# A change to a kernel

A Trainium2 kernel in Tile. Each change is traced through the code before it is run; then its result is given, and at the end why.

## The reference

~~~python
import math
import jax, jax.numpy as jnp
from jax import lax
import numpy as np
D_MODEL = 2048
BATCH = 1
SEQ = 256
DEPTH = 2
N_MIXERS = 2
N_CONV_LAYERS = (DEPTH + 1) // 2
N_SB_LAYERS = DEPTH // 2
N_HEADS = 16
HEAD_DIM = D_MODEL // N_HEADS
CONV_WIDTH = 31
FFN_CONV_WIDTH = 3
D_FF = 5632
BLOCK_Q = 128
RMS_EPS = 1e-6
LN_EPS = 1e-5
kernel_name = "hybrid_conformer_stickbreaking_convffn_adaln"
def rms_norm(x, g):
    xf = x.astype(jnp.float32)
    y = xf * lax.rsqrt(jnp.mean(xf * xf, axis=-1, keepdims=True) + RMS_EPS)
    return (y * g.astype(jnp.float32)).astype(x.dtype)
def layer_norm(x, g, b):
    xf = x.astype(jnp.float32)
    mu = jnp.mean(xf, axis=-1, keepdims=True)
    var = jnp.mean(jnp.square(xf - mu), axis=-1, keepdims=True)
    y = (xf - mu) * lax.rsqrt(var + LN_EPS)
    return (y * g.astype(jnp.float32) + b.astype(jnp.float32)).astype(x.dtype)
def ada_ln(c, w, b):
    mod = jax.nn.silu(c) @ w + b
    shift, scale, gate = jnp.split(mod, 3, axis=-1)
    return shift[:, None, :], scale[:, None, :], gate[:, None, :]
def causal_depthwise_conv(x, w, b):
    width, ch = w.shape
    y = lax.conv_general_dilated(
        x, w[:, None, :].astype(x.dtype), window_strides=(1,),
        padding=[(width - 1, 0)], dimension_numbers=('NWC', 'WIO', 'NWC'),
        feature_group_count=ch)
    return y + b
def conformer_conv_module(h, pw1_w, pw1_b, dw_w, dw_b, ln_g, ln_b, pw2_w, pw2_b):
    u = h @ pw1_w + pw1_b
    val, gt = jnp.split(u, 2, axis=-1)
    u = val * jax.nn.sigmoid(gt)
    u = causal_depthwise_conv(u, dw_w, dw_b)
    u = jax.nn.silu(layer_norm(u, ln_g, ln_b))
    return u @ pw2_w + pw2_b
def stick_breaking_attention(q, k, v):
    bsz, nh, t_len, dh = q.shape
    n_blk = t_len // BLOCK_Q
    scale = 1.0 / math.sqrt(dh)
    qb = q.reshape(bsz, nh, n_blk, BLOCK_Q, dh).transpose(2, 0, 1, 3, 4)
    kpos = jnp.arange(t_len)
    def one_block(args):
        qi, blk = args
        z = jnp.einsum('bhqd,bhkd->bhqk', qi, k).astype(jnp.float32) * scale
        qpos = blk * BLOCK_Q + jnp.arange(BLOCK_Q)
        mask = kpos[None, :] < qpos[:, None]
        log_beta = jax.nn.log_sigmoid(z)
        log_keep = jnp.where(mask, jax.nn.log_sigmoid(-z), 0.0)
        after = lax.cumsum(log_keep, axis=3, reverse=True) - log_keep
        a = jnp.where(mask, jnp.exp(log_beta + after), 0.0)
        return jnp.einsum('bhqk,bhkd->bhqd', a.astype(v.dtype), v)
    out = lax.map(one_block, (qb, jnp.arange(n_blk)))
    return out.transpose(1, 2, 0, 3, 4).reshape(bsz, nh, t_len, dh)
def stick_breaking_mixer(h, qkv_w, o_w):
    bsz, t_len, d = h.shape
    qkv = (h @ qkv_w).reshape(bsz, t_len, 3, N_HEADS, HEAD_DIM)
    qkv = qkv.transpose(2, 0, 3, 1, 4)
    o = stick_breaking_attention(qkv[0], qkv[1], qkv[2])
    o = o.transpose(0, 2, 1, 3).reshape(bsz, t_len, d)
    return o @ o_w
def conv_ffn(h, up_w, dw_w, dw_b, down_w):
    u = causal_depthwise_conv(h @ up_w, dw_w, dw_b)
    gt, val = jnp.split(u, 2, axis=-1)
    return (jax.nn.silu(gt) * val) @ down_w
def setup_inputs(seed: int = 0) -> dict:
    key = jax.random.key(seed)
    ks = jax.random.split(key, 24)
    D, F = D_MODEL, D_FF
    nrm = jax.random.normal
    f32 = jnp.float32
    return {
        'x': nrm(ks[0], (BATCH, SEQ, D), f32),
        'c': nrm(ks[1], (BATCH, D), f32),
        'mix_norm_g': 1.0 + 0.01 * nrm(ks[2], (DEPTH, D), f32),
        'mix_mod_w': nrm(ks[3], (DEPTH, D, 3 * D), f32) * (0.5 * D ** -0.5),
        'mix_mod_b': 0.01 * nrm(ks[4], (DEPTH, 3 * D), f32),
        'cv_pw1_w': nrm(ks[5], (N_CONV_LAYERS, D, 2 * D), f32) * D ** -0.5,
        'cv_pw1_b': 0.01 * nrm(ks[6], (N_CONV_LAYERS, 2 * D), f32),
        'cv_dw_w': nrm(ks[7], (N_CONV_LAYERS, CONV_WIDTH, D), f32) * CONV_WIDTH ** -0.5,
        'cv_dw_b': 0.01 * nrm(ks[8], (N_CONV_LAYERS, D), f32),
        'cv_ln_g': 1.0 + 0.01 * nrm(ks[9], (N_CONV_LAYERS, D), f32),
        'cv_ln_b': 0.01 * nrm(ks[10], (N_CONV_LAYERS, D), f32),
        'cv_pw2_w': nrm(ks[11], (N_CONV_LAYERS, D, D), f32) * D ** -0.5,
        'cv_pw2_b': 0.01 * nrm(ks[12], (N_CONV_LAYERS, D), f32),
        'sb_qkv_w': nrm(ks[13], (N_SB_LAYERS, D, 3 * D), f32) * D ** -0.5,
        'sb_o_w': nrm(ks[14], (N_SB_LAYERS, D, D), f32) * D ** -0.5,
        'ffn_norm_g': 1.0 + 0.01 * nrm(ks[15], (DEPTH, D), f32),
        'ffn_mod_w': nrm(ks[16], (DEPTH, D, 3 * D), f32) * (0.5 * D ** -0.5),
        'ffn_mod_b': 0.01 * nrm(ks[17], (DEPTH, 3 * D), f32),
        'ffn_up_w': nrm(ks[18], (DEPTH, D, 2 * F), f32) * D ** -0.5,
        'ffn_dw_w': nrm(ks[19], (DEPTH, FFN_CONV_WIDTH, 2 * F), f32) * FFN_CONV_WIDTH ** -0.5,
        'ffn_dw_b': 0.01 * nrm(ks[20], (DEPTH, 2 * F), f32),
        'ffn_down_w': nrm(ks[21], (DEPTH, F, D), f32) * F ** -0.5,
        'final_norm_g': 1.0 + 0.01 * nrm(ks[22], (D,), f32),
    }
def reference(x, c, mix_norm_g, mix_mod_w, mix_mod_b, cv_pw1_w, cv_pw1_b, cv_dw_w,
              cv_dw_b, cv_ln_g, cv_ln_b, cv_pw2_w, cv_pw2_b, sb_qkv_w, sb_o_w,
              ffn_norm_g, ffn_mod_w, ffn_mod_b, ffn_up_w, ffn_dw_w, ffn_dw_b,
              ffn_down_w, final_norm_g):
    for i in range(DEPTH):
        j = i // N_MIXERS
        shift, scale, gate = ada_ln(c, mix_mod_w[i], mix_mod_b[i])
        h = rms_norm(x, mix_norm_g[i]) * (1.0 + scale) + shift
        if i % N_MIXERS == 0:
            y = conformer_conv_module(h, cv_pw1_w[j], cv_pw1_b[j], cv_dw_w[j], cv_dw_b[j],
                                      cv_ln_g[j], cv_ln_b[j], cv_pw2_w[j], cv_pw2_b[j])
        else:
            y = stick_breaking_mixer(h, sb_qkv_w[j], sb_o_w[j])
        x = x + gate * y
        shift, scale, gate = ada_ln(c, ffn_mod_w[i], ffn_mod_b[i])
        h = rms_norm(x, ffn_norm_g[i]) * (1.0 + scale) + shift
        x = x + gate * conv_ffn(h, ffn_up_w[i], ffn_dw_w[i], ffn_dw_b[i], ffn_down_w[i])
    return rms_norm(x, final_norm_g)
_drawn_inputs = setup_inputs
def setup_inputs(seed=0):
    import zlib
    import numpy as np
    out = dict(_drawn_inputs(seed))
    spreads = {}
    factors = {'mix_norm_g': 8.0,
     'mix_mod_b': 5.209,
     'cv_pw1_b': 8.0,
     'cv_dw_b': 8.0,
     'cv_ln_g': 8.0,
     'cv_ln_b': 21.606,
     'cv_pw2_b': 8.0,
     'ffn_norm_g': 8.0,
     'ffn_mod_b': 5.09,
     'ffn_dw_b': 8.0,
     'final_norm_g': 32.481}
    for name, (base, spread) in spreads.items():
        noise = np.random.default_rng([zlib.crc32(name.encode()), seed]).standard_normal(out[name].shape)
        drawn = base * np.exp(spread * noise) if base else spread * noise
        out[name] = __import__('jax').numpy.asarray(drawn.astype(out[name].dtype))
    for name, factor in factors.items():
        out[name] = (out[name] * factor).astype(out[name].dtype)
    return out
~~~

## The kernel

This version passes the check below. Parts that the changes do not touch are left out, as marked.

~~~python
import math
from contextlib import ExitStack
import numpy as np
import concourse.bass as bass
import concourse.tile as tile
from concourse import mybir
from concourse._compat import with_exitstack
F32 = mybir.dt.float32
F32R = mybir.dt.float32r
AF = mybir.ActivationFunctionType
ALU = mybir.AluOpType
PSUM = bass.MemoryType.PSUM
P = 128
PB = 8
PW = PB * P
RMS_EPS = 1e-6
LN_EPS = 1e-5
# ... lines 18 to 36 stand in the diff
PRIORITY = 100
def plan(nbs, kts, first, stagger=4):
    seq = []
    if first > 1:
        head, nbs = nbs[:first], nbs[first:]
        s = min(stagger, len(kts) // 2)
        seq += [(n, k) for k in kts[:len(kts) - s] for n in head]
        seq += [(n, k) for n in head for k in kts[len(kts) - s:]]
    return seq + [(n, k) for n in nbs for k in kts]
class Cfg:
    def __init__(self, D, T, H, F, CW, FW):
        self.D, self.T, self.H, self.F, self.CW, self.FW = D, T, H, F, CW, FW
        KD = self.KD = D // P
        KF = self.KF = F // P
        self.GH = 4
        self.rows0 = min(ROWS, KD // 4)
# ... lines 53 to 73 left out
        pl["pw2"] = plan(kd, kd, 8)
        self.halves = [list(range(KF // 2)), list(range(KF // 2, KF))]
        for i in range(2):
            for h, js in enumerate(self.halves):
                up = [n for j in js for n in (j, j + KF)]
                if h == 0:
                    pl[f"up{i}0a"] = plan(up[:FIRST], kd, FIRST, STAGGER)
                    pl[f"up{i}0b"] = plan(up[FIRST:], kd, 2, STAGGER)
                else:
                    pl[f"up{i}1a"] = plan(up[:2], kd, 1)
                    pl[f"up{i}1b"] = plan(up[2:], kd, 1)
                pl[f"down{i}{h}"] = plan(kd, js, 4)
        GH = self.GH
        for g in range(H // GH):
            hs = list(range(g * GH, (g + 1) * GH))
            qk = [n for h in hs for n in (h, H + h)]
            pl[f"qk{g}a"] = plan(qk[:FIRST], kd, FIRST if g == 0 else 1, STAGGER)
            pl[f"qk{g}b"] = plan(qk[FIRST:], kd, 1)
# ... lines 92 to 94 left out
        order = ["pw1", "pw2", "up00a", "up00b", "up01a", "down00", "up01b", "down01"]
        for g in range(H // GH):
            order += [f"qk{g}a", f"v{g}"] if g == 0 else [f"v{g}", f"qk{g}a"]
            order.append(f"qk{g}b")
        self.order = order + ["o", "up10a", "up10b", "up11a", "down10", "up11b", "down11"]
@with_exitstack
def hybrid_trunk(ctx: ExitStack, tc: tile.TileContext, cfg: Cfg, io: dict):
    nc = tc.nc
    D, T, H = cfg.D, cfg.T, cfg.H
    KD, KF, CW, FW = cfg.KD, cfg.KF, cfg.CW, cfg.FW
    NT = T // P
    SC = 1.0 / math.sqrt(D // H)
    const = ctx.enter_context(tc.tile_pool(name="const", bufs=1))
    xpool = ctx.enter_context(tc.tile_pool(name="xpool", bufs=1))
    hpool = ctx.enter_context(tc.tile_pool(name="hpool", bufs=1))
    raw_pool = ctx.enter_context(tc.tile_pool(name="raw", bufs=6))
    w_pool = ctx.enter_context(tc.tile_pool(name="wsplit", bufs=4))
    tmp = ctx.enter_context(tc.tile_pool(name="tmp", bufs=2))
    mpool = ctx.enter_context(tc.tile_pool(name="mpool", bufs=3))
    acc = ctx.enter_context(tc.tile_pool(name="acc", bufs=5, space=PSUM))
    aux = ctx.enter_context(tc.tile_pool(name="aux", bufs=1, space=PSUM))
# ... lines 116 to 119 left out
    def psum_b():
        return aux.tile([P, 512], F32, name="auxb", bufs=2)
    def t256(name="t", bufs=6):
        return tmp.tile([P, T], F32, name=name, bufs=bufs)
    xall = xpool.tile([P, KD * T], F32, name="x")
    xs = [xall[:, k * T:(k + 1) * T] for k in range(KD)]
# ... lines 126 to 142 left out
    cpar = {}
    def pc(name, i0=0, n=None):
        if name in cfg.ccols:
            t, (a, b) = cpar["t"], cfg.ccols[name]
# ... lines 147 to 151 left out
    pace = {"rate": 0.0, "credit": 0.0, "side": 0.0, "steps": 0.0, "heads": 2}
    def advance(gens, k):
        for g in list(gens[:k]):
            if next(g, "end") == "end":
                gens.remove(g)
    def tick():
        pace["steps"] += pace["side"]
        while pace["steps"] >= 1.0:
            pace["steps"] -= 1.0
            advance(side, pace["heads"])
        pace["credit"] += pace["rate"]
        while pace["credit"] >= 1.0:
            pace["credit"] -= 1.0
            advance(fill, 1)
# ... lines 166 to 174 left out
    def drain(gens):
        while gens:
# ... lines 177 to 182 left out
    def load_next():
# ... lines 184 to 188 left out
        raws.append((blocks, v, n))
    def split_next(later=False):
        blocks, v, n = raws[len(parts)]
        if stream[len(parts)][0] == "pw1":
            parts.append((blocks, v, None))
# ... lines 194 to 197 left out
        parts.append((blocks, wh, wl))
# ... lines 199 to 203 left out
    def pieces(name):
        for i in range(-(-len(cfg.plans[name]) // PB)):
# ... lines 206 to 208 left out
            while len(raws) < min(len(stream), at + 1 + look["load"]):
                load_next()
            while len(parts) < min(len(stream), at + 1 + look["split"]):
                split_next()
            yield parts[at]
    def set_rate(name):
        for stem, rate in RATES.items():
            if name.startswith(stem):
                pace["rate"], pace["credit"] = rate
    def gemm(name, xh, xl, done, after=None, width=None, halves=0, ready=None, quiet=0,
             banks=()):
        set_rate(name)
        left, ps, paired, banks = {}, {}, [], list(banks)
        todo = -(-len(cfg.plans[name]) // PB)
        for nb, _ in cfg.plans[name]:
            left[nb] = left.get(nb, 0) + 1
        for blocks, wh, wl in pieces(name):
            for b, (nb, kt) in enumerate(blocks):
                while ready and not ready(kt):
                    advance(side, pace["heads"])
                first = nb not in ps
                if first and len(ps) < halves:
                    first = not paired
                    bank = psum_acc() if first else paired.pop()
                    ps[nb] = bank[:, 0:T] if first else bank[:, T:2 * T]
                    if first:
                        paired.append(bank)
                elif first:
                    ps[nb] = (banks.pop(0) if banks else psum_acc)()[:, :width or T]
                o = ps[nb]
                left[nb] -= 1
                c = slice(b * P, (b + 1) * P)
                nc.tensor.matmul(o, wh[:, c], xh[kt], start=first, stop=False, skip_group_check=halves > 0)
                nc.tensor.matmul(o, wh[:, c], xl[kt], start=False, stop=False, skip_group_check=halves > 0)
                nc.tensor.matmul(o, wl[:, c], xh[kt], start=False, stop=left[nb] == 0, skip_group_check=halves > 0)
                if left[nb] == 0:
                    with tc.high_priority(offset=PRIORITY):
                        done(nb, ps[nb])
            todo -= 1
            if todo < quiet:
                pace["rate"] = 0.0
            (after or tick)()
    modv = {m: const.tile([P, 3 * KD], F32, name=f"v_{m}") for m in ("mix0", "ffn0", "mix1", "ffn1")}
    mt_at = {"mix0": list(range(2 * KD)), "ffn0": list(range(4 * cfg.rows0, KD)) + list(range(2 * KD, 3 * KD))}
    mr_at = {"mix0": list(range(2 * KD // 4, 3 * KD // 4)),
             "ffn0": list(range(cfg.rows0)) + list(range(KD // 4, 2 * KD // 4))}
    bname = {"mix0": "mix_b0", "ffn0": "ffn_b0", "mix1": "mix_b1", "ffn1": "ffn_b1"}
    gname = {"mix0": "mix_g0", "ffn0": "ffn_g0", "mix1": "mix_g1", "ffn1": "ffn_g1"}
    macc = const.tile([P, 3 * KD], F32, name="macc")
    moda, have = {}, set()
# ... lines 259 to 262 left out
    def mod_reduce(m, nb, v):
        nc.vector.tensor_tensor_reduce(out=v, in0=v, in1=csr, scale=1.0, scalar=0.0, op0=ALU.mult, op1=ALU.add,
                                       accum_out=macc[:, nb:nb + 1])
    def mod_sum(m, nb, n):
        nc.vector.tensor_tensor(modv[m][:, nb:nb + n], macc[:, nb:nb + n], pc(bname[m], nb, n), op=ALU.add)
    def mod_scale(m, k0, n):
        if m not in moda:
            moda[m] = const.tile([P, KD], F32, name="a_" + m)
        nc.vector.scalar_tensor_tensor(moda[m][:, k0:k0 + n], modv[m][:, KD + k0:KD + k0 + n], 1.0,
                                       pc(gname[m], k0, n), op0=ALU.add, op1=ALU.mult)
    def mod_part(m, part, first=0, mark=True):
        ahead = []
        for nb in range(part * KD + first, (part + 1) * KD):
            ahead.append((nb, mod_load(m, nb)))
            if len(ahead) > 1:
                mod_reduce(m, *ahead.pop(0))
            yield
        mod_reduce(m, *ahead.pop(0))
        mod_sum(m, part * KD + first, KD - first)
        if part == 1:
            mod_scale(m, 0, KD)
        if mark:
            have.add((m, part))
        yield
    def need(m, *parts):
        while not all((m, p) in have for p in parts):
            advance(fill, 1)
    def gate(m, nb):
        return modv[m][:, 2 * KD + nb:2 * KD + nb + 1]
    def h_tiles(i):
        return [hpool.tile([P, T + 2], F32R, name=f"{n}{i}") for n in ("hh", "hl")]
    def skewed(pool, kind, low, name):
        return pool.tile([P, T + 8 * SKEW[kind][low]], F32R, name=name)[:, :T]
    def split_act(t, hh, hl, bias=None):
        if bias is None:
            nc.scalar.copy(hh, t)
            nc.vector.tensor_tensor(hl, t, hh.bitcast(F32), op=ALU.subtract)
        else:
            nc.scalar.activation(hh, t, AF.Identity, bias=bias)
            nc.vector.scalar_tensor_tensor(hl, t, bias, hh.bitcast(F32), op0=ALU.add, op1=ALU.subtract)
    class Rms:
        def __init__(self):
            self.n = 0
            self.sum = tmp.tile([P, T], F32, name="sumsq", bufs=1)
        def add(self, x, engine=nc.gpsimd):
            sq = self.sum if self.n == 0 else t256()
            nc.scalar.activation(sq, x, AF.Square)
            self.n += 1
            self.last = sq
            if 1 < self.n < KD:
                engine.tensor_tensor(self.sum, self.sum, sq, op=ALU.add)
# ... lines 314 to 320 left out
    def std_of(ps, eps):
        std = t256()
        nc.scalar.activation(std, ps[:, :T], AF.Sqrt, bias=eps)
        return std
    def rstd_of(ps, eps):
        std = std_of(ps, eps)
        rs = tmp.tile([P, T], F32, name="rstd", bufs=1)
        nc.vector.reciprocal(rs, std)
        return rs
    def modulate_tile(m, kt, rs, pool=False):
        t = t256("tm" if kt >= KD - STAGGER else "t", 2 if kt >= KD - STAGGER else 6)
        hh, hl = [v[:, :T] for v in h_tiles(kt)]
        a, b = moda[m][:, kt:kt + 1], modv[m][:, kt:kt + 1]
        if pool:
            nc.gpsimd.tensor_tensor(t, xs[kt], rs, op=ALU.mult)
            nc.scalar.activation(t, t, AF.Identity, bias=b, scale=a)
            split_act(t, hh, hl)
        else:
            nc.vector.scalar_tensor_tensor(t, xs[kt], a, rs, op0=ALU.mult, op1=ALU.mult)
            split_act(t, hh, hl, bias=b)
        return hh, hl
    class Entry:
# ... lines 343 to 351 stand in the diff
            nc.vector.scalar_tensor_tensor(hl[:, :T], xs[kt], a, hh[:, :T].bitcast(F32), op0=ALU.mult, op1=ALU.subtract)
            self.raw[kt] = hh, hl
            if (self.m, 0) in have:
                self.shift()
        def shift(self):
            for kt in range(self.shifted, len(self.raw)):
                hh, hl = self.raw[kt]
                b = modv[self.m][:, kt:kt + 2]
                nc.scalar.copy(hh[:, T:], b)
                nc.vector.tensor_tensor(hl[:, T:], b, hh[:, T:].bitcast(F32), op=ALU.subtract)
            self.shifted = len(self.raw)
        def product(self, name, done, table=None):
            need(self.m, 0)
            self.shift()
            n, state = len(cfg.plans[name]), {"i": 0}
            def after():
                state["i"] += 1
                i = state["i"]
                if i >= max(1, min(2, n // PB - 1)) and self.rs is None:
                    self.rs = self.rms.rstd()
                    if table:
                        act_tables(table)
                if self.rs is not None:
                    free = KD if i * PB >= n else min(i * PB // FIRST, max(0, KD - STAGGER))
                    with tc.high_priority(offset=PRIORITY if i * PB >= n else 0):
                        for kt in range(len(self.h), free):
                            self.h[kt] = modulate_tile(self.m, kt, self.rs, pool=kt % 8 < 5)
                tick()
            def scaled(nb, ps):
                b = tmp.tile([P, 2], F32, name="bcol", bufs=4)
# ... lines 382 to 384 left out
                nc.scalar.activation(t, t, AF.Identity, bias=b[:, 0:1])
                done(nb, t)
            gemm(name, [self.raw[k][0] for k in range(KD)], [self.raw[k][1] for k in range(KD)], scaled, after=after,
                 width=T + 2)
            return [self.h[k][0] for k in range(KD)], [self.h[k][1] for k in range(KD)]
    with ExitStack() as cv:
        cpool = cv.enter_context(tc.tile_pool(name="conv", bufs=1))
        early = ExitStack()
        cpool2 = early.enter_context(tc.tile_pool(name="conv2", bufs=1))
        cpar["t"] = cpool.tile([P, cfg.nccols], F32, name="cpar")
# ... lines 395 to 398 left out
        load(io["cparams"], cpar["t"])
        rms = Rms()
        for kt in range(KD):
            rms.add(xs[kt], nc.vector)
# ... lines 403 to 406 left out
        rs = rms.rstd()
# ... lines 408 to 412 left out
        def gate_done():
            nc.vector.tensor_tensor(gb, modv["mix0"][:, 2 * KD:3 * KD], pc("pw2_b"), op=ALU.mult)
            have.add(("mix0", 2))
        def scale_done():
            mod_scale("ffn0", 0, KD)
            have.add(("ffn0", 1))
        rows_of = [("mix0", 2 * KD // 4, KD // 4, gate_done), ("ffn0", KD // 4, KD // 4, scale_done),
                   ("ffn0", 0, cfg.rows0, lambda: None)]
        row_chunks = [(m, c0 + i, k0) for m, c0, n, _ in rows_of for i in range(n) for k0 in range(0, KD, 4)]
        row_tiles, nrow = [], {"n": 0, "near": sum(map(len, ROWS_AT.values())) + ROWS_TAIL, "bias": False}
        row_ring = ["m"] * 3 + ["r"] * MORE_ROWS + ["w"] * SPLIT_ROWS
        row_homes = [row_ring[i % len(row_ring)] for i in range(nrow["near"] - 7)] + ["r"] * 4 + ["m"] * 3
        def load_rows(most=1):
# ... lines 426 to 433 stand in the diff
                src = io["mr_" + m][mr_at[m].index(c), :, k0 * 512:(k0 + 4) * 512]
                if home == "w":
                    v = [w_pool.tile([P, PW], F32R, name=x).bitcast(F32) for x in ("wh", "wl")]
                    for i in range(2):
                        load(src[:, i * PW:(i + 1) * PW], v[i])
# ... lines 439 to 444 stand in the diff
                row_tiles.append((v, home))
                nrow["n"] += 1
                most -= 1
        def mod_rows():
            later = nrow["later"] = []
            for m, c0, n, done in rows_of:
                ps = psum_a() if n else None
                for i in range(n):
                    for k0 in range(0, KD, 4):
                        v = row_tiles.pop(0)[0]
                        first, last = i == 0 and k0 == 0, i == n - 1 and k0 + 4 >= KD
                        for g in range(4):
                            nc.tensor.matmul(ps[32 * g:32 * g + 32, :], hot[:, k0 + g, 31 - i:63 - i],
                                             v[g], start=first, stop=last,
                                             tile_position=(0, 32 * g))
                        load_rows()
                        if later and (later[0][0] or nrow["bias"]):
                            later.pop(0)[1]()
                        if last:
                            rows = cpool.tile([P, 512], F32, name="rows")
                            nc.scalar.copy(rows, ps)
                        yield
                if n:
                    ps2 = psum_acc()
                    def turn(rows=rows, n=n, ps2=ps2):
                        for b in range(4):
                            nc.tensor.matmul(ps2[:, b * n:(b + 1) * n], rows[:, b * P:(b + 1) * P], sel[:, :n],
                                             start=True, stop=True)
                    def bias(m=m, c0=c0, n=n, ps2=ps2, done=done):
                        o = modv[m][:, c0 * 4:(c0 + n) * 4].rearrange("p (c b) -> p b c", b=4)
                        v = pc(bname[m], c0 * 4, n * 4).rearrange("p (c b) -> p b c", b=4)
                        nc.vector.tensor_tensor(o, ps2[:, :4 * n].rearrange("p (b c) -> p b c", b=4), v, op=ALU.add)
                        done()
                    later += [(True, turn), (False, bias)]
            while later:
                later.pop(0)[1]()
# ... lines 481 to 492 stand in the diff
        ready = {"k": 0}
        ys = [cpool.tile([P, T], F32, name=f"y{j}") for j in range(KD)]
        for kt in range(KD):
            nc.gpsimd.tensor_tensor(ys[kt], xs[kt], rs, op=ALU.mult)
        htiles = [h_tiles(kt) for kt in range(KD)]
        hf = [v[0][:, :T].bitcast(F32) for v in htiles]
        spare = [v[1] for v in htiles[:PRODUCTS]]
        homes_of_taps = [v[1][:, i:i + P].bitcast(F32) for v in htiles[PRODUCTS:] for i in (0, P)]
        ident = homes_of_taps.pop()
# ... lines 502 to 504 left out
        def start_tile():
# ... lines 506 to 512 left out
            nc.scalar.activation(hf[kt], ys[kt], AF.Identity, bias=modv["mix0"][:, kt:kt + 1],
# ... lines 514 to 523 left out
        def pw1_piece(piece):
            blocks, w, _ = piece
            for b, (nb, kt) in enumerate(blocks):
                j = nb % KD
                first = j not in banks
                if first:
                    banks[j], left[j] = (homes.pop(0) if homes else psum_acc)(), 2 * KD
                left[j] -= 1
                nc.tensor.matmul(banks[j][:, nb // KD * T:(nb // KD + 1) * T], w[:, b * P:(b + 1) * P], hf[kt],
                                 start=first, stop=left[j] == 0, skip_group_check=True)
        def gate_act(j):
            sg = t256()
            nc.scalar.activation(sg, banks[j][:, T:2 * T], AF.Sigmoid, bias=pc("pw1_b", j + KD, 1))
            return sg
        def gate_mul(j, sg):
            nc.vector.scalar_tensor_tensor(us[j % UBUFS][:, PADW:], banks.pop(j)[:, :T], pc("pw1_b", j, 1), sg,
# ... lines 540 to 546 stand in the diff
        def conv_first(j):
            if len(conv_banks) < 2:
                conv_banks.append(psum_b())
            conv_ps[j] = conv_banks[j % 2][:, j // 2 % 2 * T:(j // 2 % 2 + 1) * T]
            nc.scalar.activation(conv_ps[j], us[j % UBUFS][:, PADW:], AF.Identity, bias=pc("cdb", j, 1),
                                 scale=tap(j, PADW))
        def tap_matrix(j, i, home):
            diag[j, i] = home
            nc.scalar.activation(home, ident, AF.Copy, scale=tap(j, PADW - LATE_PE + i))
        def conv_tensor(j):
            tens_ps[j] = psum_acc()[:, :T]
            for i in range(LATE_PE):
                k = PADW - LATE_PE + i
                nc.tensor.matmul(tens_ps[j], diag.pop((j, i)), us[j % UBUFS][:, k:k + T], start=i == 0,
                                 stop=i == LATE_PE - 1)
        def conv_tap(j, k):
            nc.vector.scalar_tensor_tensor(conv_ps[j], us[j % UBUFS][:, k:k + T], tap(j, k), conv_ps[j],
                                           op0=ALU.mult, op1=ALU.add)
        prods = []
        def conv_prod(j, i):
            v = spare.pop(0) if spare else hpool.tile([P, T + 2], F32R, name=f"hl{len(prods) % PRODUCTS}")
            prods.append(v)
            pr = v[:, :T].bitcast(F32)
            nc.scalar.activation(pr, us[j % UBUFS][:, i:i + T], AF.Copy, scale=tap(j, i))
            return pr
        def conv_sum(j):
            if late_tile(j):
# ... lines 574 to 580 stand in the diff
                             tile_position=(0, 32 * g))
        def y_sum(j):
            if j == 0:
                st["y0"] = psum_acc()
            if j == M0:
                st["y1"] = psum_acc()
            if j < KD - 2:
                n, ps, end = (j, st["y0"], M0) if j < M0 else (j - M0, st["y1"], KD - 2 - M0)
                col_sum(ps, n, ys[j], n + 4 >= end)
            else:
                nc.tensor.matmul(st["y1"][:, T:2 * T], ones_d, ys[j], start=False, stop=j == KD - 1,
                                 skip_group_check=True)
        def y_sums(j):
            waiting.append(j)
            if j in (3, M0 - 1, M0 + 3) or j >= KD - 3:
                while waiting:
                    y_sum(waiting.pop(0))
        def gather_copy(name):
            st["g" + name] = t256()
            nc.scalar.copy(st["g" + name], st[name][:, :T])
        def gather(name):
            nc.tensor.matmul(st[name][:, T:2 * T], ones_q, st.pop("g" + name), start=True, stop=name == "y0",
                             skip_group_check=True)
        def first_mean():
            nc.scalar.activation(m1, st["y0"][:, T:2 * T], AF.Copy, scale=KD / M0)
            nc.vector.scalar_tensor_tensor(dm, m1, (KD - JC) / KD - 1.0, st["y0"][:, T:2 * T], op0=ALU.mult, op1=ALU.add)
# ... lines 607 to 624 left out
        for i in range(KD * HEAD // PB):
            pw1_piece(next(pw1))
            if (i + 1) % (HEAD // PB) == 0:
                start_tile()
        fill.append(mods0())
# ... lines 630 to 640 left out
        for i in range(NH, KD):
            done = min(c for c in range(KD) if upto[c] + 2 >= (i - NH + 1) * per_pair)
            if i < KD - 1:
                gates_at.setdefault(min(done + 2, i - 1), []).append(i)
        centred, squares, squared = 0, [], []
        sgs = {j: gate_act(j) for j in range(2)}
        for j in range(2):
            gate_mul(j, sgs.pop(j))
        conv_first(0)
        for _ in range(2):
            pw1_piece(next(pw1))
        for c in range(KD + 1):
            late = gates_at.get(c, [])
            squared, squares = [(j, y_square(j)) for j in squares], []
            if c < M0 + 6:
# ... lines 656 to 664 left out
            for s in range(nd):
                if s < len(taps):
                    conv_tap(*taps[s])
                while c < KD and made < min(pool_taps(c), (s + 1) * pool_taps(c) // (nd - 4) + 1):
                    pr = conv_prod(c, made)
                    if made == 1:
                        nc.gpsimd.tensor_tensor(ys[c], prev, pr, op=ALU.add)
                    elif made > 1:
                        nc.gpsimd.tensor_tensor(ys[c], ys[c], pr, op=ALU.add)
# ... lines 674 to 678 left out
                if s in (0, 7, 14)[:upto[c] - (upto[c - 1] if c else 0)]:
                    pw1_piece(next(pw1))
                if s in ROWS_AT.get(c, ()):
                    advance(fill, 1)
                if c == KD and s == 0:
                    low = split_next(later=True)
                if s == 4:
                    for j, sq in squared:
                        y_square_sum(j, sq)
                    squared = []
# ... lines 689 to 711 stand in the diff
                if s == 12:
                    for j in late:
                        sgs[j] = gate_act(j)
# ... lines 715 to 735 stand in the diff
        squared = [(KD - 2, y_square(KD - 2))]
        act_tables("sqrt_and_others")
        conv_sum(KD - 1)
        y_centre(KD - 1)
        squared.append((KD - 1, y_square(KD - 1)))
        y_sum(KD - 1)
        for j, sq in squared:
            y_square_sum(j, sq)
        nc.vector.tensor_tensor(dm, dm, st["y1"][:, T:2 * T], op=ALU.add)
        var = t256()
        nc.scalar.activation(var, dm, AF.Square)
        nc.vector.tensor_tensor(ys[0], ys[0], dm, op=ALU.subtract)
        nc.vector.tensor_tensor(var, st["sq"][:, T:2 * T], var, op=ALU.subtract)
        nc.vector.tensor_tensor(ys[1], ys[1], dm, op=ALU.subtract)
        rs = rstd_of(var, eps_l)
        act_tables("silu_and_others")
        for _ in range(ROWS_TAIL):
# ... lines 753 to 759 stand in the diff
                zt.append(t256())
                if j > 1:
                    nc.vector.tensor_tensor(ys[j], ys[j], dm, op=ALU.subtract)
                nc.vector.tensor_tensor(zt[j], ys[j], rs, op=ALU.mult)
                nc.scalar.activation(zt[j], zt[j], AF.Silu, bias=pc("ln_b", j, 1), scale=pc("ln_g", j, 1))
            if j == 1:
                low()
            if j > 0:
                zs.append([skewed(zpool, "z", n == "zl", f"{n}{j - 1}") for n in ("zh", "zl")])
                split_act(zt[j - 1], *zs[j - 1])
            if j in (1, 2, 4):
                split_next()
            if j == 3 and nrow["later"] and not nrow["later"][0][0]:
                nrow["later"].pop(0)[1]()
        look["split"] = 3
        nrow["bias"] = True
        in_order(here)
        entry = Entry("ffn0")
        def pw2_done(nb, ps):
            need("mix0", 2)
# ... lines 780 to 788 stand in the diff
        NG = KF // 2 + 1
        with ExitStack() as fs:
            gpool = fs.enter_context(tc.tile_pool(name=f"g{i}", bufs=1))
            gh, gl = [None] * KF, [None] * KF
            pend = {}
            def conv3(ps, nb):
                y = t256()
                w = lambda k: pc(f"fdw{i}", nb * FW + k, 1)
                nc.scalar.activation(y, ps[:, :T], AF.Identity, bias=pc(f"fdb{i}", nb, 1), scale=w(FW - 1))
                for k in range(FW - 1):
                    s = FW - 1 - k
                    nc.vector.scalar_tensor_tensor(y[:, s:], ps[:, :T - s], w(k), y[:, s:],
                                                   op0=ALU.mult, op1=ALU.add)
                return y
            def up_done(nb, ps):
# ... lines 804 to 807 left out
                yg, yv = pend.pop(j), pend.pop(j + KF)
# ... lines 809 to 815 left out
            def down_done(h):
                def done(nb, ps):
                    nc.vector.scalar_tensor_tensor(xs[nb], ps[:, :T], gate(m, nb), xs[nb],
                                                   op0=ALU.mult, op1=ALU.add)
                    if h == 1 and i == 0:
                        out.add(nb)
                    elif h == 1:
                        out.add(xs[nb])
                        nc.scalar.activation(xs[nb], xs[nb], AF.Copy, scale=pc("fin_g", nb, 1))
                return done
            hh, hl = entry.product(f"up{i}0a", up_done, "silu_and_others")
            gemm(f"up{i}0b", hh, hl, up_done, banks=[psum_b, psum_a])
            gemm(f"up{i}1a", hh, hl, up_done)
            need(m, 2)
            gemm(f"down{i}0", gh, gl, down_done(0))
            gemm(f"up{i}1b", hh, hl, up_done)
            act_tables("sqrt_and_others")
            gemm(f"down{i}1", gh, gl, down_done(1), quiet=QUIET)
    def mods1():
        yield from mod_part("ffn0", 2)
        for m, part in (("mix1", 1), ("mix1", 0), ("mix1", 2), ("ffn1", 1), ("ffn1", 0), ("ffn1", 2)):
            yield from mod_part(m, part)
    fill.append(mods1())
    entry1 = Entry("mix1")
    ffn(0, entry, entry1)
    pace["side"] = 1.0
    with ExitStack() as at:
        apool = at.enter_context(tc.tile_pool(name="attn", bufs=1))
        t2 = at.enter_context(tc.tile_pool(name="attn2", bufs=2))
# ... lines 845 to 848 left out
        qk, vs = {}, {}
# ... lines 850 to 853 left out
        def attention(h):
            q, k, v, vc = qk[h], qk[H + h], vs[h // GH], (h % GH) * P
            yield
# ... lines 857 to 860 left out
            e = t2.tile([P, CO], F32, name="e", bufs=3)
# ... lines 862 to 864 left out
            nc.scalar.activation(lg, e, AF.Ln, bias=one_c)
            mk = t2.tile([P, CO], F32, name="e", bufs=3)
            nc.vector.scalar_tensor_tensor(mk, z, 0.0, lg, op0=ALU.max, op1=ALU.add)
# ... lines 868 to 871 left out
            mh = t2.tile([P, CO], F32R, name="mh", bufs=1)
            ml = t2.tile([P, CO], F32R, name="ml", bufs=1)
            yield
            nc.scalar.copy(mh, mk)
            nc.vector.tensor_tensor(ml, mk, mh.bitcast(F32), op=ALU.subtract)
            yield
            yield
# ... lines 879 to 884 left out
            a = t2.tile([P, CO], F32, name="e", bufs=3)
# ... lines 886 to 889 left out
            yield
            yield
# ... lines 892 to 899 left out
        def start_head(h):
            if h in qk and H + h in qk and h // GH in vs:
                side.append(attention(h))
        def qk_done(nb, ps):
            if nb < H:
                t = t2.tile([P, T], F32, name="q", bufs=2)
                nc.scalar.activation(t, ps[:, :T], AF.Copy, scale=SC)
            else:
                t = t2.tile([P, T], F32, name="k", bufs=3)
                nc.vector.tensor_copy(t, ps[:, :T])
            qk[nb] = t
            start_head(nb % H)
        def v_product(g):
            vps = [(psum_b if g == 0 else psum_acc)() for _ in range(NT)]
# ... lines 914 to 916 left out
            for blocks, wh, wl in pieces(name):
                for k in range(len(blocks) // GH):
                    kt = blocks[k * GH][1]
                    w = slice(k * VN, (k + 1) * VN)
                    for t in range(NT):
                        xh, xl = hh[kt][:, t * P:(t + 1) * P], hl[kt][:, t * P:(t + 1) * P]
# ... lines 923 to 926 left out
                tick()
# ... lines 928 to 933 left out
        for g in range(H // GH):
            if g == 0:
                hh, hl = entry1.product("qk0a", qk_done, "natural_log_exp_and_others")
                v_product(g)
            else:
                v_product(g)
                gemm(f"qk{g}a", hh, hl, qk_done)
            gemm(f"qk{g}b", hh, hl, qk_done)
        entry = Entry("ffn1")
        def o_done(nb, ps):
            if not entry.raw:
                act_tables("sqrt_and_others")
            nc.vector.scalar_tensor_tensor(xs[nb], ps[:, :T], gate("mix1", nb), xs[nb], op0=ALU.mult, op1=ALU.add)
            entry.add(nb)
        need("mix1", 2)
        act_tables("sqrt_and_others")
        gemm("o", oh, ol, o_done, ready=lambda kt: oh[kt] is not None, quiet=QUIET)
    assert not side
    rms = Rms()
    ffn(1, entry, rms)
    drain(fill)
    std = rms.rstd(root=True)
    rs = tmp.tile([P, T], F32, name="rstd", bufs=1)
# ... lines 957 to 974 left out
    for i, (nb, kt) in enumerate(seq):
# ... lines 976 to 980 left out
def layout(inp, H):
    inp = {k: np.asarray(v) for k, v in inp.items()}
    x = inp["x"][0]
    T, D = x.shape
# ... lines 985 to 987 left out
    KD, KF = cfg.KD, cfg.KF
    par = np.zeros((P, cfg.ncols), np.float32)
    cpar = np.zeros((P, cfg.nccols), np.float32)
# ... lines 991 to 993 left out
    def cput(name, a):
        s, e = cfg.ccols[name]
        cpar[:, s:e] = a
# ... lines 997 to 1015 left out
    a = {
        "params": par,
        "cparams": cpar,
# ... lines 1019 to 1022 left out
    mats = {"pw1": inp["cv_pw1_w"][0], "pw2": inp["cv_pw2_w"][0], "o": inp["sb_o_w"][0]}
    for name, seq in cfg.plans.items():
        if name in mats:
            w = mats[name]
        elif name.startswith("up"):
            w = inp["ffn_up_w"][int(name[2])]
        elif name.startswith("down"):
# ... lines 1030 to 1034 left out
    mods = {"mix0": inp["mix_mod_w"][0], "ffn0": inp["ffn_mod_w"][0], "mix1": inp["mix_mod_w"][1],
            "ffn1": inp["ffn_mod_w"][1]}
    for m, w in mods.items():
# ... lines 1038 to 1040 left out
        elif m == "ffn0":
# ... lines 1042 to 1058 left out
def kernel(**inputs):
    import concourse.bacc as bacc
    from concourse.bass_utils import run_bass_kernel_spmd as run
# ... lines 1062 to 1066 left out
~~~

## The check

Each version is built for the chip and then run in the instruction-level simulator with its race detector on. The run must end, and the outputs must be finite and agree with the reference within bounds. A version can fail by a data race, a semaphore race, a deadlock, NaN or inf, wrong values, a read of memory that it has not written, or a refusal by the build. The simulator fills memory that was never written with NaN and refuses most reads of bytes that still belong to an earlier tile. Tile gives a tile its slot at its first write; tiles of one tag take their slots in the order in which the code first writes them, while other ready work may be reordered; a deadlock over slots is found when the kernel is built.

## Change 1, to the kernel above

~~~diff
--- before.py
+++ after.py
@@ -18,19 +18,18 @@
 FIRST = 4
 STAGGER = 2
 POOL_TAPS = 11
-LATE = 2
-LATE_POOL, LATE_PE = 7, 11
-PRODUCTS = 10
+LATE_POOL, LATE_PE = 7, 13
+PRODUCTS = 9
 SKEW = {"z": (1, 1), "g0": (1, 1), "g1": (1, 1), "o": (1, 1)}
 HEAD = 16
 UBUFS = 9
 M0 = 6
 MORE_ROWS = 4
 SPLIT_ROWS = 3
-ROWS = 2
-ROWS_AT = {**{c: (11,) for c in (2, 4, 6, 8, 10, 12)}, 13: (8, 16), 14: (8, 10, 12, 14), 15: (2, 6, 8, 11), 16: (2,)}
+ROWS = 3
+ROWS_AT = {**{c: (11,) for c in range(1, 13)}, 14: (8, 12, 16), 15: (2, 11, 13, 15)}
 ROWS_TAIL = 5
-RATES = {"pw2": (0.8, 0.0), "up": (0.25, 0.25), "down": (0.4, 0.0), "qk": (0.3, 0.0), "v": (0.3, 0.0),
+RATES = {"pw2": (1.0, 0.0), "up": (0.25, 0.25), "down": (0.4, 0.0), "qk": (0.3, 0.0), "v": (0.3, 0.0),
          "o": (0.4, 0.0), "up00a": (0.0, 0.0), "qk0a": (0.0, 0.0),
          "up00b": (0.27, -1.5), "up10a": (0.0, 0.0), "up10b": (0.25, -2.0), "v0": (0.3, -1.0)}
 QUIET = 6
@@ -343,9 +342,10 @@
         def __init__(self, m):
             self.m, self.rms, self.raw, self.h = m, Rms(), {}, {}
             self.rs, self.shifted = None, 0
-        def add(self, kt):
+        def add(self, kt, square=True):
             need(self.m, 1)
-            self.rms.add(xs[kt])
+            if square:
+                self.rms.add(xs[kt])
             a = moda[self.m][:, kt:kt + 1]
             hh, hl = h_tiles(kt)
             nc.scalar.activation(hh[:, :T], xs[kt], AF.Copy, scale=a)
@@ -426,8 +426,8 @@
             while row_chunks and most:
                 n = nrow["n"]
                 near = n < nrow["near"]
-                home = row_homes[n] if near else "m"
-                cap = {"m": 3 if near else 2, "r": MORE_ROWS, "w": SPLIT_ROWS}[home]
+                home = row_homes[n] if near else "z" if "z" in cpar and n % 3 == 0 else "m"
+                cap = {"m": 3 if near else 2, "r": MORE_ROWS, "w": SPLIT_ROWS, "z": 1}[home]
                 if sum(t[1] == home for t in row_tiles) >= cap:
                     break
                 m, c, k0 = row_chunks.pop(0)
@@ -439,6 +439,7 @@
                     v = [v[g // 2][:, g % 2 * 512:(g % 2 + 1) * 512] for g in range(4)]
                 else:
                     v = (cpool2.tile([P, 4 * 512], F32, name="mrow", bufs=MORE_ROWS) if home == "r" else
+                         cpar["z"].tile([P, 4 * 512], F32, name="zrow") if home == "z" else
                          mpool.tile([P, 4 * 512], F32, name="mraw"))
                     load(src, v)
                     v = [v[:, g * 512:(g + 1) * 512] for g in range(4)]
@@ -481,12 +482,7 @@
                 yield
         def mods0():
             part = mod_part("ffn0", 0, 4 * cfg.rows0, mark=False) if cfg.rows0 * 4 < KD else iter(())
-            for _ in mod_rows():
-                yield
-                if nrow["bias"]:
-                    nrow["steps"] = nrow.get("steps", 0) + 1
-                    if nrow["steps"] > 5 and nrow["steps"] % 3 == 0:
-                        next(part, None)
+            yield from mod_rows()
             yield from part
             have.add(("ffn0", 0))
         gb = cpool.tile([P, KD], F32, name="gb")
@@ -540,7 +536,7 @@
                                            op0=ALU.add, op1=ALU.mult)
         tap = lambda j, k: pc("cdw", j * CW + k, 1)
         conv_ps, conv_banks, tens_ps, diag = {}, [], {}, {}
-        late_tile = lambda j: j >= KD - LATE
+        late_tile = lambda j: j == KD - 1
         pool_taps = lambda j: LATE_POOL if late_tile(j) else POOL_TAPS
         def vector_taps(j):
             return list(range(pool_taps(j), PADW - LATE_PE if late_tile(j) else PADW))
@@ -574,7 +570,7 @@
                 nc.vector.tensor_tensor(ys[j], ys[j], tens_ps.pop(j), op=ALU.add)
             nc.vector.tensor_tensor(ys[j], ys[j], conv_ps.pop(j), op=ALU.add)
         st = {}
-        JC = M0 + 2
+        JC = M0 + 3
         def col_sum(ps, n, v, last):
             g = n % 4
             nc.tensor.matmul(ps[32 * g:32 * g + 32, :T], ones_d[:, 0:32], v, start=n < 4, stop=last,
@@ -689,23 +685,24 @@
                     if c == KD:
                         gather_copy("sq")
                         gather("sq")
-                if (c, s) == (M0 + 2, 12):
+                if (c, s) == (M0 + 3, 4):
                     gather_copy("y0")
                     gather("y0")
-                if (c, s) == (M0 + 3, 8):
+                if (c, s) == (M0 + 4, 16):
                     first_mean()
+                if (c, s) == (KD - 1, 12):
+                    gather_copy("y1")
+                    gather("y1")
                 if s == (3 if c < KD else 0) and c > 1:
                     conv_sum(c - 2)
                     if c - 2 >= JC:
                         y_centre(c - 2)
                         squares.append(c - 2)
                     if c == KD:
-                        gather_copy("y1")
-                        gather("y1")
                         y_sum(c - 2)
                 if s == 4 and 1 < c < KD:
                     y_sums(c - 2)
-                if s in (6, 10) and c > M0 + 3 and centred < JC:
+                if s in (6, 10) and c > M0 + 4 and centred < JC:
                     y_centre(centred, nc.gpsimd)
                     squares.append(centred)
                     centred += 1
@@ -715,21 +712,14 @@
                 if s == 15:
                     for j in late:
                         gate_mul(j, sgs.pop(j))
-                if s == (16 if c + 1 in late else 11) and c + 1 < KD:
+                if s == (16 if c + 1 in late or c == KD - 2 else 11) and c + 1 < KD:
                     conv_first(c + 1)
-                if c in (KD - LATE - 4, KD - LATE - 3) and s % 3 == 2 and homes_of_taps and len(diag) < LATE_PE:
-                    tap_matrix(KD - 2, len(diag), homes_of_taps.pop(0))
-                if c == KD - 2 and s == 0:
-                    conv_tensor(KD - 2)
-                if c == KD - 2 and s == 3:
+                if c in (KD - 5, KD - 4) and s % 2 == 1 and len(diag) < LATE_PE:
+                    tap_matrix(KD - 1, len(diag), homes_of_taps.pop(0))
+                if c == KD - 2 and s == 13:
                     sg = gate_act(KD - 1)
-                if c == KD - 2 and s == 5:
+                if c == KD - 2 and s == 15:
                     gate_mul(KD - 1, sg)
-                if c == KD - 2 and 5 < s < 6 + LATE_PE:
-                    i = s - 6
-                    if i % 2 == 0:
-                        v = hpool.tile([P, T + 2], F32R, name=f"hh{i // 2}")
-                    tap_matrix(KD - 1, i, v[:, i % 2 * P:(i % 2 + 1) * P].bitcast(F32))
                 if c == KD - 2 and s == nd - 1:
                     conv_tensor(KD - 1)
         assert centred == JC and squares == [KD - 2]
@@ -753,7 +743,7 @@
             advance(fill, 1)
         assert all(home == "m" for _, home in row_tiles)
         early.close()
-        zpool = cv.enter_context(tc.tile_pool(name="z", bufs=1))
+        zpool = cpar["z"] = cv.enter_context(tc.tile_pool(name="z", bufs=1))
         zs, zt = [], []
         for j in range(KD + 1):
             if j < KD:
@@ -780,9 +770,21 @@
             t = t256()
             nc.scalar.activation(t, ps[:, :T], AF.Identity, bias=gb[:, nb:nb + 1], scale=gate("mix0", nb))
             nc.vector.tensor_tensor(xs[nb], xs[nb], t, op=ALU.add)
-            entry.add(nb)
+            entry.rms.add(xs[nb])
+            final.append(nb)
+        final = []
+        def add_final(most=2):
+            while final and most and ("ffn0", 1) in have:
+                with tc.high_priority(offset=PRIORITY):
+                    entry.add(final.pop(0), square=False)
+                most -= 1
+        def after():
+            tick()
+            add_final()
         act_tables("sqrt_and_others")
-        gemm("pw2", [z[0] for z in zs], [z[1] for z in zs], pw2_done, halves=8)
+        gemm("pw2", [z[0] for z in zs], [z[1] for z in zs], pw2_done, halves=8, after=after)
+        need("ffn0", 1)
+        add_final(KD)
         drain(fill)
     def ffn(i, entry, out):
         m = f"ffn{i}"
~~~

### Trace

1. The diff in order.
   - Constants: LATE is removed. LATE_PE goes 11 to 13, PRODUCTS 10 to 9, ROWS 2 to 3. ROWS_AT and the pw2 rate change.
   - `Entry.add` gains `square`.
   - `load_rows` gains home "z" and tag `zrow`.
   - `mods0` is reduced to `yield from`.
   - Only tile 15 is late, and JC goes 8 to 9.
   - The gathers of y0 and y1, `first_mean`, `conv_first`, `tap_matrix`, `gate_act` and `gate_mul` move in the c/s grid.
   - `zpool` is stored in `cpar["z"]`.
   - `pw2_done` defers `entry.add` through `final` and `add_final`.

2. Tap homes. `htiles[PRODUCTS:]` is tiles 9..15, so 7 tiles give 14 halves. `ident = homes_of_taps.pop()` leaves 13, which is LATE_PE. `tap_matrix` runs at c = 11 and 12 on odd s below 13 matrices. With 19 vector taps (11..29) per ordinary tile, c = 11 gives s = 1,3,..,17, nine matrices, and c = 12 gives the other four. No pop meets an empty list. The products now cycle `hl{len(prods) % PRODUCTS}` over hl0..hl8, so no new product tile takes the tag of a home in hl9..hl15. The two sets are disjoint.

3. Tap coverage of tile 15. Pool taps are 0..6, vector taps `range(7, 30 - 13)` are 7..16, tensor taps k = 17..29, and `conv_first` takes tap 30: 31 taps, each once. Tile 14 is now ordinary: pool 0..10, vector 11..29, tap 30. `conv_sum(14)` therefore pops no `tens_ps`, and none is made for it.

4. Does tile 15's data exist when it is read? At c = 14, `gate_act` comes at s = 13, `gate_mul` writes us[6] at s = 15, `conv_first(15)` at s = 16 (the condition names c == KD - 2), and `conv_tensor(15)` at s = nd - 1. Tile 14 has 19 taps, so nd should reach 19 and s = 18 is last. Each writer precedes its reader. Buffer 6 previously held tile 6, whose taps are long over.

5. The mean with JC = 9. y0 sums tiles 0..5, flushed at j = 5 (c = 7, s = 4). It is gathered at (9,4) and `first_mean` runs at (10,16). The first centring is at c = 11: s = 3 for tile 9, and s = 6 for tile 0. Tiles 6..9 wait and flush at j = M0 + 3 = 9, c = 11, s = 4. Tiles 6..8 are thus summed raw, since the in-place centring reaches 6 and 7 at c = 14 and 8 at c = 15. Tiles 9..15 are summed after centring. The sum equals raw minus 7/16 m1, so the offset from m1 is Y - 9/16 m1, and the code's factor `(KD - JC) / KD - 1.0` is -9/16. Centring slots are c = 11..16 with two each, twelve for nine tiles, so `centred == JC` holds. Tile 8 is squared at the top of c = 16, leaving `squares == [14]`.

6. y1 gather at (15,12). y_sum(13) is flushed at c = 15, s = 4, the last column sum with n = 7. The gather uses `start=True` on the upper half, after the lower half was copied by `gather_copy`. y_sum(14) at c = 16 and y_sum(15) then accumulate with `start=False` in that half. The Trainium skill's PSUM page says a first matmul clears the whole bank's written bits on the quadrants it writes but no data; the lower half is finished and copied, so nothing is lost. Does c = 15 reach s = 12 with ten vector taps? The lines that set nd are left out. The old code placed eleven tap matrices at c = 14 in s = 6..16 with only twelve vector taps there, so nd was not the tap count of a late tile. The printed lines show no shortfall.

7. Row steps. Twelve at c = 1..12, three at c = 14, four at c = 15, five in the tail: 24, the value of `near`. `row_homes` has 17 + 4 + 3 = 24 entries. Ring entries 0..9 fill first. Pops 5 and 6 and the tops of c = 7 and 8 load r tiles 13..16, pops 7..12 stop at the r cap, and pops 13..16 load 17..20. Pops 17..19 load m tiles 21..23, 20 and 21 stop, 22 and 23 load 24 and 25 as "m". The queue is [24, 25], both "m", so the assert before `early.close()` holds and no r tile outlives its pool.

8. The z home. After pop 24, n = 26 is "m"; after pop 25, n = 27 is "z" with none queued; after 26, n = 28 is "m"; after 28, n = 30 is "z", with 27 already popped. The queue stays at two until the chunks run out, so no empty pop. The matmuls reading zrow are issued before `load_rows()` asks for the next one, so the single slot is freed by earlier code. The last load is inside the `cv` block because `drain(fill)` is.

9. Space. zrow is 8192 bytes beside 32 z tiles of 264 x 4 = 1056 bytes. `early.close()` frees at least 4 x 8192 bytes of mrow before. The other members of conv2 are not all printed, so a total cannot be formed.

10. PSUM slots in `acc` (5). y1 is first written at c = 11, after y0's last reader at (10,16), and sq follows at c = 12. At c = 15 the seventeenth row step, s = 11, runs `turn` and writes ps2. Live are y1, sq, tens_ps[15], ps2: four. In pw2, `halves=8` takes four banks plus ps2, which `bias` releases on the first tick; the next ps2 comes about nine ticks in, again the fifth. No sixth live tile appears.

11. Deferred entry. `entry.rms.add` counts all sixteen tiles, and `square=False` avoids a second count. `final` is first-in first-out, so `raw` fills in order 0..15 as `shift` assumes. `add_final` waits for `("ffn0", 1)`; after the gemm, `need` and `add_final(KD)` finish the rest before `product`. It takes no t256 tile, and the last square keeps its slot until `rstd` reads it. Its xs reads follow the update in `pw2_done` by data dependence.

12. `mods0`. rows0 = min(3, 4) = 3, so rows cover columns 0..11 and `mod_part` starts at 12. `mod_sum` writes 12..15. `mod_rows` ends with `while later`, so all biases land before `have.add`. `mt_at` and `mr_at` use the same rows0.

13. Weighing. No fault was followed to a failure. The riskiest new access is the y1 gather moved to (15,12), closed by the j >= KD - 3 flush at s = 4 and by `start=True` before y_sum(14). What remains open is the unseen nd at c = 15 and the unseen space total. The forecast is a pass.

Verdict before the run: it passes the check (chance of passing: 83 in 100).

### Result

The version passed the check.

## Why change 1 passed

A near version gave wrong values:

~~~text
output 0 (1, 256, 2048): relative error 1.410e-01 (under 2e-2 is asked for); farthest at (0, 1, 952): 99.01509094238281 for 0.10583753138780594
~~~

From that version to this one:

~~~diff
--- before.py
+++ after.py
@@ -713,5 +713,5 @@
                     for j in late:
                         gate_mul(j, sgs.pop(j))
-                if s == (16 if c + 1 in late else 11) and c + 1 < KD:
+                if s == (16 if c + 1 in late or c == KD - 2 else 11) and c + 1 < KD:
                     conv_first(c + 1)
                 if c in (KD - 5, KD - 4) and s % 2 == 1 and len(diag) < LATE_PE:
~~~

The easiest break was the order of tile 15's own steps inside c == KD - 2, that is c = 14. `gate_act(KD - 1)` stands at s = 13 and `gate_mul(KD - 1, sg)`, which fills `us[15 % UBUFS]`, that is us[6], at s = 15. `conv_first(15)` reads that buffer. The condition `s == (16 if c + 1 in late or c == KD - 2 else 11)` puts it at s = 16, after the write.

The near version lacks `or c == KD - 2`. Tile 15 is never in `late`, because the line `if i < KD - 1:` keeps it out of `gates_at`, so c + 1 = 15 is absent at c = 14. `conv_first(15)` then runs at s = 11, four steps before the write. us[6] still holds tile 6, written and initialised, so the read is legal and ordered in program order, and no NaN or race is reported. Tap 30 of tile 15 is taken from tile 6's channels, which corrupts that tile's convolution and its share of the layer norm sums. That fits the finite message, "relative error 1.410e-01". The rule comes from the code: dependencies follow the order in which the code traces reads and writes.

On a chip. No chip run of this version is shown, and a pass in the simulator leaves that open.

The trace in hindsight. The forecast was right. Step 4 decided it: it placed `gate_mul` at s = 15 before `conv_first(15)` at s = 16 and named the clause `c == KD - 2`, the very words that the near version lacks. It did not work out that s = 11 would read tile 6's old contents. Steps 4 and 6 rest on the left-out lines that set nd: step 4 says it "should reach 19", and step 6 needs s = 12 at c = 15. The passing run settles that s = 16 at c = 14 and s = 12 at c = 15 are reached, since `gate_mul` and `conv_first` at c = 14 and the y1 gather at c = 15 evidently ran; it does not settle that nd is 19. It also settles the space total that step 9 left open. Step 10 is false in one detail: `bias` of the first row group does not wait for the first tick of pw2. Its `turn` ran at (15,11), so the line `if j == 3 and nrow["later"] and not nrow["later"][0][0]` runs `bias` in the z loop, and ps2 is free before pw2 takes its four banks. The step's conclusion of no sixth live tile still stands.

To carry over. When a change moves a producer to a later slot of an unrolled schedule, recheck every reader of that buffer in the same slot grid, above all where a rotating buffer still holds an older tile and the early read is silently legal.
